# A change to a kernel

A Trainium2 kernel in Tile. Each change is traced through the code before it is run; then its result is given, and at the end why.

## The inputs

From the reference program:

~~~python
D_MODEL = 2048
BATCH = 1
SEQ = 256
DEPTH = 1
SSM_WIDTH = D_MODEL // 2
SSM_GROUP = 16
SSM_GROUPS = SSM_WIDTH // SSM_GROUP
SSM_STATE = 64
DT_MIN = 0.001
DT_MAX = 0.1
ATTN_HEADS = 8
HEAD_DIM = 128
ATTN_WIDTH = ATTN_HEADS * HEAD_DIM
MOBA_BLOCK = 256
MOBA_TOPK = 3
Q_BLOCK = 128
REL_BUCKETS = 32
REL_MAX_DIST = 128
D_FF = 4 * D_MODEL
N_MOD = 6
EPS = 1e-6
NEG_INF = -1e30
IN_WIDTH = SSM_WIDTH + 3 * ATTN_WIDTH + 2 * D_MODEL
kernel_name = "hybrid_s5_moba_gated_block"
_drawn_inputs = setup_inputs
def setup_inputs(seed: int = 0) -> dict:
    key = jax.random.key(seed)
    ks = jax.random.split(key, 24)
    f32 = jnp.float32
    nrm = lambda k, shape, s: jax.random.normal(k, shape, f32) * s
    n_idx = jnp.arange(SSM_STATE, dtype=f32)
    a_re = -0.5 + nrm(ks[4], (DEPTH, SSM_GROUPS, SSM_STATE), 0.01)
    a_im = math.pi * n_idx + nrm(ks[5], (DEPTH, SSM_GROUPS, SSM_STATE), 0.01)
    log_dt = jax.random.uniform(ks[6], (DEPTH, SSM_GROUPS), f32,
                                math.log(DT_MIN), math.log(DT_MAX))
    return {
        "x": nrm(ks[0], (BATCH, SEQ, D_MODEL), 1.0),
        "c": nrm(ks[1], (BATCH, D_MODEL), 1.0),
        "rel_bias": nrm(ks[2], (REL_BUCKETS, ATTN_HEADS), 0.5),
        "w_ada": nrm(ks[3], (DEPTH, D_MODEL, N_MOD * D_MODEL), 0.5 * D_MODEL ** -0.5),
        "b_ada": nrm(ks[7], (DEPTH, N_MOD * D_MODEL), 0.02),
        "norm_mix_g": 1.0 + nrm(ks[8], (DEPTH, D_MODEL), 0.02),
        "w_in": nrm(ks[9], (DEPTH, D_MODEL, IN_WIDTH), D_MODEL ** -0.5),
        "ssm_a_re": a_re,
        "ssm_a_im": a_im,
        "ssm_log_dt": log_dt,
        "ssm_b_re": nrm(ks[10], (DEPTH, SSM_GROUPS, SSM_STATE, SSM_GROUP), (2 * SSM_GROUP) ** -0.5),
        "ssm_b_im": nrm(ks[11], (DEPTH, SSM_GROUPS, SSM_STATE, SSM_GROUP), (2 * SSM_GROUP) ** -0.5),
        "ssm_c_re": nrm(ks[12], (DEPTH, SSM_GROUPS, SSM_GROUP, SSM_STATE), (2 * SSM_STATE) ** -0.5),
        "ssm_c_im": nrm(ks[13], (DEPTH, SSM_GROUPS, SSM_GROUP, SSM_STATE), (2 * SSM_STATE) ** -0.5),
        "ssm_d": nrm(ks[14], (DEPTH, SSM_WIDTH), 1.0),
        "w_glu": nrm(ks[15], (DEPTH, SSM_WIDTH, SSM_WIDTH), SSM_WIDTH ** -0.5),
        "b_glu": nrm(ks[16], (DEPTH, SSM_WIDTH), 0.02),
        "w_proj_ssm": nrm(ks[17], (DEPTH, SSM_WIDTH, D_MODEL), SSM_WIDTH ** -0.5),
        "w_proj_attn": nrm(ks[18], (DEPTH, ATTN_WIDTH, D_MODEL), ATTN_WIDTH ** -0.5),
        "w_out": nrm(ks[19], (DEPTH, D_MODEL, D_MODEL), D_MODEL ** -0.5),
        "norm_mlp_g": 1.0 + nrm(ks[20], (DEPTH, D_MODEL), 0.02),
        "w_ff1": nrm(ks[21], (DEPTH, D_MODEL, D_FF), D_MODEL ** -0.5),
        "w_ff2": nrm(ks[22], (DEPTH, D_FF, D_MODEL), D_FF ** -0.5),
        "norm_final_g": 1.0 + nrm(ks[23], (D_MODEL,), 0.02),
    }
def setup_inputs(seed=0):
    import zlib
    import numpy as np
    out = dict(_drawn_inputs(seed))
    spreads = {}
    factors = {'rel_bias': 3.412,
     'norm_mix_g': 8.0,
     'ssm_a_re': 64.0,
     'ssm_a_im': 64.0,
     'ssm_log_dt': 64.0,
     'ssm_b_re': 64.0,
     'ssm_b_im': 64.0,
     'ssm_c_re': 64.0,
     'ssm_c_im': 64.0,
     'w_glu': 2.732,
     'b_glu': 64.0,
     'norm_mlp_g': 6.184,
     'norm_final_g': 8.323}
    for name, (base, spread) in spreads.items():
        noise = np.random.default_rng([zlib.crc32(name.encode()), seed]).standard_normal(out[name].shape)
        drawn = base * np.exp(spread * noise) if base else spread * noise
        out[name] = __import__('jax').numpy.asarray(drawn.astype(out[name].dtype))
    for name, factor in factors.items():
        out[name] = (out[name] * factor).astype(out[name].dtype)
    return out
~~~

## The kernel

This version passes the check below. Parts that the changes do not touch are left out, as marked.

~~~python
import math
from contextlib import ExitStack, nullcontext
import numpy as np
import concourse.bacc as bacc
import concourse.bass as bass
import concourse.tile as tile
from concourse import mybir
from concourse.bass_utils import run_bass_kernel_spmd as _run
from concourse.masks import make_identity
F32 = mybir.dt.float32
F32R = mybir.dt.float32r
I32 = mybir.dt.int32
AF = mybir.ActivationFunctionType
OP = mybir.AluOpType
AX = mybir.AxisListType
P = 128
S = 256
D = 2048
KT = D // P
DFF = 8192
H = 8
# ... lines 22 to 69 left out
class Kern:
    def __init__(self, ctx, tc, a, out):
        self.tc, self.nc, self.a, self.out = tc, tc.nc, a, out
        e = ctx.enter_context
        self.cp = e(tc.tile_pool(name="cp", bufs=1))
        self.big = e(tc.tile_pool(name="big", bufs=1))
        self.wp = e(tc.tile_pool(name="wp", bufs=3))
# ... lines 77 to 79 left out
        self.early = True
        self.last = self.gate = self.hgate = self.agate = None
        self.gates = []
        self.pend = []
        self.tno = 0
        self.turn = None
# ... lines 86 to 93 stand in the diff
        return self.tc.high_priority(offset=HOT)
    def bank(self, name):
        return self.ps.tile([P, 512], F32, name=name, tag="mm", bufs=5)
    def four(self, name):
        if self.spare:
            self.spare = False
            banks = [self.bank(f"{name}0")] + [self.aux(f"{name}{b}") for b in range(1, 4)]
            with self.tc.high_priority(offset=OFF):
                for o in banks[1:] if self.cover else ():
                    self.nc.tensor.matmul(o, self.ah[:, 0, 0:P], self.a2[:, 0], start=True, stop=True)
# ... lines 104 to 110 left out
    def aux(self, name):
        return self.ps.tile([P, 512], F32, name=name, tag="ax", bufs=3)
    def tmp(self, name):
        return self.bank(name) if self.early else self.aux(name)
    def slot(self, tag, shape, dt=F32, name=None):
        return self.big.tile(shape, dt, name=name or tag, tag=tag, bufs=1)
    def after(self, ins=None):
        return self.tc.issue_after(ins.ins) if ins else nullcontext()
    def pin(self, ins):
        return self.tc.keep_in_program_order(ins)
    def idle(self, n, gate=None):
        o = self.unread[:, 0:P]
        for _ in range(n):
            with self.after(gate):
                self.nc.tensor.matmul(o, self.ones, self.ones, start=True, stop=True)
    def lane(self, name, jobs, rate, credit=0.0):
        self.lanes[name] = [list(jobs), rate, credit]
# ... lines 128 to 139 left out
    def load(self, src, kt, c0):
        w = self.wp.tile([P, 1024], F32, name="wraw", tag="wraw", bufs=7)
        if isinstance(kt, list):
            rows = src[kt[0] * P:(kt[0] + 2) * P, c0:c0 + 512].rearrange("(k p) c -> p k c", p=P)
            self.last = self.nc.sync.dma_start(w.rearrange("p (k c) -> p k c", k=2), rows)
        else:
# ... lines 146 to 153 stand in the diff
        return s
    def stream(self, src, kts, c0, homes=()):
        homes = list(homes)
        kts, nxt = list(kts), None
        for i, kt in enumerate(kts):
            with self.tc.high_priority(offset=OFF):
                w = nxt if nxt is not None else self.load(src, kt, c0)
                nxt = None
                home = homes.pop(0) if homes else None
                if home:
                    hi, lo = home
                else:
                    hi = self.wp.tile([P, 1024], F32R, name="whi", tag="whi", bufs=4)
                    lo = self.wp.tile([P, 1024], F32R, name="wlo", tag="wlo", bufs=4)
                self.gate, self.hgate = self.gates.pop(0) if self.gates else (None, None)
                self.tno += 1
                if self.pend and self.pend[0][0] <= self.tno - 2:
                    self.gate = self.pend.pop(0)[1]
# ... lines 172 to 179 stand in the diff
            self.step()
    def prime(self, *args):
        gen = self.stream(*args)
        self.primed = (next(gen), gen)
    def flow(self, *args):
        if self.primed:
            first, gen = self.primed
            self.primed = None
            yield first
# ... lines 189 to 191 left out
    def seeded(self, banks, seed):
        for o, d in zip(banks, seed or ()):
            with self.tc.high_priority(offset=OFF), self.after(self.seedgate):
                self.nc.scalar.copy(*d(o))
# ... lines 196 to 200 left out
        for banks in gen:
# ... lines 202 to 205 left out
    def gemm_n(self, *args, **kw):
        return self.run(self.steps_n(*args, **kw))
    def steps_t(self, src, kts, c0, xh, xl, koff=0, mid={}, homes=(), seed=None):
        nc = self.nc
        banks = self.four("pt")
        full = self.seeded(banks, seed)
        n = len(kts)
        for i, (kt, hi, lo) in enumerate(self.flow(src, kts, c0, homes)):
# ... lines 214 to 230 left out
    def gemm_d(self, src, kts, c0, x2):
        nc = self.nc
        banks = self.four("pd")
        pairs = self.pairs(list(kts))
        n = len(pairs)
        for i, (ks, hi, lo) in enumerate(self.stream(src, pairs, c0)):
            last = i == n - 1
# ... lines 238 to 250 left out
    def steps_n(self, src, kts, c0, xh, xl, koff=0, tail=1, mid={}, homes=(), seed=None):
        nc = self.nc
        banks = self.four("pn")
# ... lines 254 to 283 left out
    def ada_first(self, j, kt, done, home=None, gate=None):
# ... lines 285 to 287 left out
        def load(i):
            if home is None:
                w = st[i] = self.wp.tile([P, 1024], F32, name="wraw", tag="wraw", bufs=7)
            else:
                w = st[i] = home[i]
            with self.after(self.last):
                ld = nc.sync.dma_start(w, self.a["wan"][j, kt, i])
            if self.early or home is not None:
                self.last = ld
        def total(i):
            w = st.pop(i).rearrange("p (k n) -> p k n", k=8)
            if i == 0:
                st["p"] = self.aux("adap")
            p = st["p"][:, 0:P]
            with self.after(self.ss_last if self.early else gate):
                for k in range(8):
# ... lines 304 to 316 stand in the diff
        return ([(lambda i=i: load(i), lambda i=i: total(i)) for i in range(2)], fold, lambda: st["last"])
    def ada_job(self, vec, k0, n, done, ring=None):
        nc, v = self.nc, self.nc.vector
        pc = self.cp.tile([P, 2 * n], F32, name="pc", tag=f"pc{n}", bufs=3)
        st = {}
        def load(i):
            w = st[i] = ring.pop(0) if ring else self.wp.tile([P, 1024], F32, name="wraw", tag="wraw", bufs=7)
            r0 = vec * D + (k0 + i // 2) * P
            with self.after(self.last):
                ld = nc.sync.dma_start(w, self.a["wat"][r0:r0 + P, (i % 2) * 1024:(i % 2 + 1) * 1024])
            if self.early:
                self.last = ld
        def total(i):
            w = st.pop(i)
            with self.after(self.agate or (None if self.early else self.done[-1][0])):
                v.scalar_tensor_tensor(w, w, 1.0, self.cb[:, (i % 2) * 1024:(i % 2 + 1) * 1024], op0=OP.mult,
# ... lines 333 to 338 left out
    def shift_job(self, row, wb):
        nc, v = self.nc, self.nc.vector
        st = {}
        def load(i):
            w = st[i] = self.wp.tile([P, 1024], F32, name="wraw", tag="wraw", bufs=7)
            with self.after(self.last):
                nc.sync.dma_start(w, self.a["w1t"][i])
# ... lines 346 to 353 left out
    def ada_wide(self, vec, k0, n, done, ring):
        nc, v = self.nc, self.nc.vector
        pc = self.cp.tile([P, n], F32, name="pw", tag=f"pw{n}", bufs=3)
        st = {}
        def load(i):
            w = st[i] = ring.pop(0)
            r0 = vec * D + (k0 + i) * P
            for h in range(2):
                with self.after(self.last):
                    self.wide_ld = nc.sync.dma_start(w[:, h * 1024:(h + 1) * 1024],
                                                     self.a["wat"][r0:r0 + P, h * 1024:(h + 1) * 1024])
# ... lines 365 to 380 left out
    def ringed(self, units, free):
# ... lines 382 to 384 left out
        def first(some):
            for i in some:
                loads[i]()
# ... lines 388 to 393 left out
        for ld, total in units:
# ... lines 395 to 400 left out
    def ada_bcast(self, cols, dst, gate=None):
        p = self.aux("adab")
        for i in range(4):
            with self.after(gate):
                self.nc.tensor.transpose(p[:, i * P:(i + 1) * P], cols[:, i:i + 1].to_broadcast([P, P]), self.ident)
        self.nc.scalar.copy(dst, p)
    def col(self, name, n):
        return self.cp.tile([P, n], F32, name=name, tag=name)
    def consts(self):
        nc, a = self.nc, self.a
        self.mpos = self.col("mpos", 1)
        nc.gpsimd.memset(self.mpos, MAGIC)
        self.half = self.col("half", 1)
        nc.gpsimd.memset(self.half, 0.5)
        self.mneg = self.col("mneg", 1)
        nc.gpsimd.memset(self.mneg, -MAGIC)
# ... lines 417 to 434 stand in the diff
        self.bada = [self.cols[:, 40 + 16 * i:56 + 16 * i] for i in range(6)]
    def load_x(self):
        self.x = self.slot("X16", [P, 2, D], name="x")
        def piece(t, c):
            with self.after(None if self.early else self.last):
                self.nc.sync.dma_start(self.x[:, t, c], self.a["x"][0, t * P:(t + 1) * P, c])
        return [lambda t=t, c=c: piece(t, slice(c, c + 1024)) for c in (0, 1024) for t in range(2)]
    def rstd(self, ss, n, name):
# ... lines 443 to 446 left out
        nc.vector.tensor_scalar(v, ss, 1.0 / D, EPS, op0=OP.mult, op1=OP.add)
        self.sq_last = nc.scalar.activation(s, v, AF.Sqrt)
        nc.vector.reciprocal(s, s)
        nc.vector.scalar_tensor_tensor(t, s, -0.5, s, op0=OP.mult, op1=OP.mult)
        nc.vector.tensor_mul(t, t, v)
        self.rs_last = nc.vector.scalar_tensor_tensor(s, t, 1.5, s, op0=OP.add, op1=OP.mult)
        return s
    def norm1(self):
        nc, v = self.nc, self.nc.vector
        x = self.x
        p = self.aux("ss")
        jk = self.slot("S1", [P, 4, 4, S], name="junk")
        for i in range(4):
            with self.after(None if i else self.silu):
                self.squared = nc.scalar.activation(jk[:, i], x[:, 4 * i:4 * i + 4, :], AF.Square)
            v.tensor_add(jk[:, i, 0:2], jk[:, i, 0:2], jk[:, i, 2:4])
# ... lines 463 to 469 stand in the diff
        v.tensor_scalar(w, p[:, 0:S], 1.0 / D, EPS, op0=OP.mult, op1=OP.add)
        self.root = self.nc.scalar.activation(s, w, AF.Abs_reciprocal_sqrt)
        v.scalar_tensor_tensor(u, s, -0.5, s, op0=OP.mult, op1=OP.mult)
        v.tensor_mul(u, u, w)
        v.scalar_tensor_tensor(s, u, 1.5, s, op0=OP.add, op1=OP.mult)
    def scale1(self, k0, gate=None, n=2):
        x = self.x[:, k0:k0 + n, :]
        with self.after(gate):
            return self.nc.vector.tensor_mul(x, x, self.R[:, None, :].to_broadcast([P, n, S]))
    def make_h1(self, k0, A, B, n=2):
        nc = self.nc
        h = self.big.tile([P, 2, S], F32, name="htmp", tag="htmp", bufs=1)
        for k in range(n):
            kt = k0 + k
            nc.scalar.activation(h[:, k, :], self.x[:, kt, :], AF.Identity, scale=A[:, kt:kt + 1],
                                 bias=B[:, kt:kt + 1])
# ... lines 486 to 488 left out
        self.tt = self.slot("T", [P, 2, 1024], name="tt")
# ... lines 490 to 513 left out
    def bias_load(self):
# ... lines 515 to 517 left out
        for g in range(4):
            src = bass.AP(tensor=s.tensor, offset=s.offset + (P - 1 - 32 * g) * H,
# ... lines 520 to 542 left out
    def ssm_params(self):
        nc, a, v = self.nc, self.a, self.nc.vector
        tmp = lambda i: self.tz0[:, 1024 + 32 * i:1056 + 32 * i]
# ... lines 546 to 575 left out
    def ssm_params2(self):
        nc, v = self.nc, self.nc.vector
        r, mag, em1, are, aim, tmp = self.scan_in
        sh, sn = tmp(10), tmp(11)
# ... lines 580 to 616 left out
        self.cmp = self.slot("S5", [P, 4, 32, 16], name="cmp")
# ... lines 618 to 624 left out
        self.cc = self.slot("QT", [P, 2, 32, 4, 16], name="cc")
# ... lines 626 to 652 left out
    def ssm_build1(self, part):
# ... lines 654 to 658 left out
        A1, A2 = [(self.Are[:, k], self.Aim[:, k]) for k in range(2)]
# ... lines 660 to 666 left out
    def ssm_build2(self, i, b):
        nc = self.nc
        self.VT = self.bp.rearrange("p i j s c -> p i j (s c)")
        p = self.aux("trv")
        for k in range(4):
            nc.tensor.transpose(p[:, k * P:(k + 1) * P],
                                self.bp[:, i, 8 * b + 2 * k:8 * b + 2 * k + 2].rearrange("p j s c -> p (j s c)"),
                                self.ident)
        pv = p.rearrange("q (k h n) -> q h k n", h=2, n=64)
        for g, h in ((0, 0), (1, 1), (0, 1), (1, 0)):
            nc.scalar.copy(self.VT[64 * h:64 * h + 64, i, 8 * b + g:8 * b + 8:2, :], pv[64 * g:64 * g + 64, h])
    def ssm_build3(self, part):
        c = self.cc
        A1, A2 = [(self.Are[:, k], self.Aim[:, k]) for k in range(2)]
        if part == 0:
            return self.cmul(c[:, 0, :, 1], c[:, 1, :, 1], *A1, c[:, 0, :, 0], c[:, 1, :, 0], neg=True)
        else:
# ... lines 684 to 721 stand in the diff
                + sum([self.parts(self.ssm_build3, i) for i in (0, 1)], [])
                + [lambda i=i, b=b: self.ssm_build2(i, b) for i in range(2) for b in range(4)] + self.ssm_build4())
    def pairs(self, kts):
        return [kts[i:i + 2] for i in range(0, len(kts), 2)]
    def make_h(self, x, kts, A, B, gate=None, to=None):
        nc = self.nc
        self.h_lo = []
        ah, al = to or (self.ah, self.al)
        for ks in self.pairs(kts):
            p = self.tmp("trh")
            for k, kt in enumerate(ks):
                for t in range(2):
                    with self.after(gate):
                        nc.tensor.transpose(p[:, k * S + t * P:k * S + (t + 1) * P],
                                            x[:, t, kt * P:(kt + 1) * P], self.ident)
# ... lines 737 to 745 left out
    def attn1(self, h):
# ... lines 747 to 753 left out
        v.scalar_tensor_tensor(s[:, 0:128], p[:, 0:128], scale, self.tz[:, 128:256, h], op0=OP.mult, op1=OP.add)
        v.scalar_tensor_tensor(s[:, 128:384], p[:, 128:384], scale, self.tz[:, :, h], op0=OP.mult, op1=OP.add)
        st = self.cp.tile([P, 6], F32, name="ast", tag="ast", bufs=2)
        v.reduce_max(st[:, 0:1], s[:, 0:128], axis=AX.X, negate=True)
        v.reduce_max(st[:, 1:2], s[:, 128:384], axis=AX.X, negate=True)
        nc.scalar.activation(s[:, 0:128], s[:, 0:128], AF.Exp, bias=st[:, 0:1], accum_out=st[:, 2:3])
        nc.scalar.activation(s[:, 128:384], s[:, 128:384], AF.Exp, bias=st[:, 1:2], accum_out=st[:, 3:4])
# ... lines 761 to 763 left out
    def attn2(self, h):
        nc = self.nc
        s, pT = self.asc[:, h % 2, 0:384], self.asc[:, h % 2, 384:768]
# ... lines 767 to 773 stand in the diff
        p3 = self.aux("pav")
        hs = slice(h * P, (h + 1) * P)
        nc.tensor.matmul(p3[:, 0:S], self.v[:, 0, hs], pT[:, 0:S], start=True, stop=True)
        nc.tensor.matmul(p3[:, P:S], self.v[:, 1, hs], pT[:, S:384], start=False, stop=True,
                         skip_group_check=True)
        nc.scalar.copy(self.yatt[:, h, :], p3[:, 0:S])
# ... lines 780 to 810 left out
    def ssm_table(self, b):
        nc, v = self.nc, self.nc.vector
# ... lines 813 to 819 stand in the diff
        nc.scalar.activation(cs, cs, AF.Abs)
        nc.scalar.activation(cs, cs, AF.Sin, scale=-2.0 * math.pi, bias=self.hpi)
        return cs, sn
    def ssm_in(self, b, tabs):
# ... lines 824 to 826 left out
        cs, sn = self.cur = tabs.pop(b)
        pr, pi = self.aux("vr"), self.aux("vi")
        for i, p in ((0, pr), (1, pi)):
            for k in range(8):
                c = slice(k * 64, (k + 1) * 64)
                for h in range(2):
                    q = slice(64 * h, 64 * h + 64)
# ... lines 834 to 843 left out
    def ssm_scan(self, b):
        v = self.nc.vector
        cs, sn = self.cur
# ... lines 847 to 852 left out
        hi = lambda z: f(z)[:, :, 1:64]
# ... lines 854 to 874 left out
    def ssm_gelu(self):
        nc, v = self.nc, self.nc.vector
        for h in range(4):
            y = self.U2[:, h, :]
            t = self.big.tile([P, 512], F32, name="gt", tag="htmp", bufs=1)
            with self.after(self.done[-1][1]):
                nc.scalar.activation(t, y, AF.Square, scale=GELU_A)
            v.scalar_tensor_tensor(t, t, 1.0, y, op0=OP.add, op1=OP.mult)
            nc.scalar.activation(t, t, AF.Tanh, scale=GELU_B)
            nc.scalar.activation(t, t, AF.Identity, scale=0.5, bias=self.half)
            v.tensor_mul(y, t, y)
    def body(self):
        nc, a, v = self.nc, self.a, self.nc.vector
        with self.hot():
            self.s4 = self.slot("S4", [P, 2048], name="s4")
            self.tz0 = self.slot("T", [P, 2048], name="tz0")
            rc = self.tz0[:, 1408:1424]
            nc.scalar.dma_start(rc, a["ccol"])
            self.rows()
            self.ones = self.s4[:, 128:256]
            v.memset(self.ones, 1.0)
# ... lines 896 to 902 stand in the diff
            x = self.x = self.slot("X16", [P, KT, S], name="xt")
            for i in range(4):
                nc.sync.dma_start(x[:, 4 * i:4 * i + 4, :], a["xt"][:, 4 * i:4 * i + 4, :])
            self.cz = self.tz0[:, 1536:2048].rearrange("p (k m) -> p k m", k=KT)
            nc.gpsimd.memset(self.cz, 0.0)
            self.silu = nc.scalar.activation(rc, rc, AF.Silu)
            v.tensor_copy(self.cz[:, :, 0], rc)
            self.cb = self.col("cb", D)
        self.consts()
        A1, B1 = self.col("A1", KT), self.col("B1", KT)
        A2, B2 = self.col("A2", KT), self.col("B2", KT)
        def fin_scale(vec, A, g, k0, n):
            s = slice(k0, k0 + n)
            def f(acc):
                v.tensor_add(A[:, s], acc, self.bada[vec][:, s])
                v.scalar_tensor_tensor(A[:, s], A[:, s], 1.0, g()[:, s], op0=OP.add, op1=OP.mult)
# ... lines 919 to 921 left out
            def f(acc):
                self.shifted = v.tensor_add(B[:, s], acc, self.bada[vec][:, s])
            return f
        def mod1(k0, n, ring):
            return (self.ada_wide(1, k0, n, fin_scale(1, A1, lambda: self.gmix, k0, n), ring)
                    + self.ada_wide(0, k0, n, fin_shift(0, B1, k0, n), ring))
# ... lines 928 to 933 left out
        def modn(kt, home=None, gates=(None, None)):
            return (self.ada_first(1, kt, fin_scale(1, A1, lambda: self.gmix, kt, 1), home and home[0:2], gates[0]),
                    self.ada_first(0, kt, fin_shift(0, B1, kt, 1), home and home[2:4], gates[1]))
        win = a["w_in"][0]
# ... lines 938 to 977 stand in the diff
        homes = {1: regs[0:4], 2: regs[4:8]}
        sums, h2 = {}, []
        def fetch(kt, j):
            def f():
                with self.tc.high_priority(offset=OF1):
                    if j == 0:
                        sums[kt] = modn(kt, homes[kt])
                    for ld, tot in sums[kt][j][0]:
                        ld()
            return f
        def follow(kt):
            def f():
                with self.tc.high_priority(offset=OF1):
                    for units, fold, last in sums[kt]:
                        for ld, tot in units:
                            with self.after(self.mm):
                                tot()
            return f
        def third(i):
            def f():
                with self.tc.high_priority(offset=OF1):
                    if i == 0:
                        ring3 = [h.rearrange("p k c -> p (k c)") for h in h4]
                        sums[3] = (self.ada_wide(1, 3, 1, fin_scale(1, A1, lambda: self.gmix, 3, 1), ring3)
                                   + self.ada_wide(0, 3, 1, fin_shift(0, B1, 3, 1), ring3))
                    if i < 2:
                        sums[3][i][0]()
                        self.last = self.wide_ld
                    if i:
                        self.lead = h2[0][0] if i == 1 else self.done[-2][0]
                        sums[3][i - 1][1]()
                        self.lead = None
                    if i == 2:
                        self.make_h1(3, A1, B1, 1)
                        self.floor = self.done[-1][0]
                        self.gates = [(self.shifted, None), (self.floor, None)]
            return f
        def finish(kt):
            def f():
                with self.tc.high_priority(offset=OF1):
                    for units, fold, last in sums[kt]:
                        fold(sums[kt][1][2]())
                    self.make_h1(kt, A1, B1, 1)
                    self.force = self.adac
                    if kt == 1:
                        self.gates += [(None, None), (self.shifted, None)]
                    else:
                        h2.append(self.done[-1])
                        self.gates += [(self.shifted, None), h2[0]]
                        self.seedgate = h2[0][1]
            return f
        def params2():
            with self.after(self.done[-1][0]):
                self.ssm_params2()
        def both(*fs):
            return lambda: [f() for f in fs]
        self.early = False
# ... lines 1035 to 1046 left out
            def f(b):
                d, view = views(which, b)
                return lambda o: (view(o), d)
# ... lines 1050 to 1067 left out
            def f(acc):
                g1t[ch] = gcol(2, ch, acc)
# ... lines 1070 to 1080 left out
        def qkvu(u, after=None, spare=False, mid={}):
# ... lines 1082 to 1090 left out
            def f():
                self.make_h1(k0, A1, B1)
                self.hdone = self.done[-1]
                ready.append(k0)
                if k0 == 8:
                    self.lanes["ada"][1] = R2
                if k0 == 14:
                    self.lanes["ada"][1] = R3
                    self.lanes["ssm"][1] = SR2
# ... lines 1100 to 1104 left out
        nop = lambda: None
        units = []
        wide = [h[:, 2 * i:2 * i + 2, :].rearrange("p k c -> p (k c)") for h in (hv, hq) for i in range(2)]
        ring = wide * 6
        for k0 in range(4, KT, 2):
            units += mod1(k0, 2, ring) + [(None, hjob(k0))]
        free = {None: ((0, 1), (2,), (3,))}
        free.update({i: (i + 4,) for i in range(20)})
        def drain(n):
# ... lines 1114 to 1121 stand in the diff
        jobs = self.ringed(units, free)
        self.lane("ada", [nop] * 3 + jobs + late, R1)
        self.lane("ssm", [nop] * SL + self.ssm_builds(), 1.0)
        order = [(0, 0, 0), (1, 0, 0), (2, 0, 0), (3, 0, 0), (4, 0, 1), (3, 1, 1), (2, 1, 1), (1, 1, 1), (0, 1, 2),
                 (1, 2, 2), (2, 2, 2), (3, 2, 2), (4, 2, 3), (0, 3, 3), (3, 3, 3)]
        def duo(ua, ub, pattern, after, gate=None, early=None):
            gens = [(self.steps_n if u[0] in (2, 4) else self.steps_t)(*place(*u), self.ah, self.al,
                                                                     seed=seeds(u[0]) if u[1] else None)
                    for u in (ua, ub)]
# ... lines 1131 to 1141 stand in the diff
                    ended = False
                if i == 0:
                    todo -= 1
# ... lines 1145 to 1147 left out
            self.run2(gens[1])
            self.strict, self.seedgate = False, None
            self.prime(*place(*after))
# ... lines 1151 to 1160 stand in the diff
        duo(order[8], order[9], (0,) * 5 + (1,) * 2 + (0,) * 2 + (1,) * 2, order[10])
        self.lanes["ssm"][1] = SR1
        qkvu(order[10], order[11])
        qkvu(order[11], order[12], True)
# ... lines 1165 to 1176 stand in the diff
        qkvu((2, 3, 3), mid={4: lambda: self.lane("m", heads[:3], .75)})
        self.flush("m")
# ... lines 1179 to 1194 left out
        self.lane("m", heads[3:] + [start], RAT, 1.0)
        self.lanes["ada"][1] = RS0
        def to_ssm():
            self.flush("m")
            self.lane("m", bgl, RSS)
            self.lanes["ada"][1] = RS1
        for i in range(1, 4):
# ... lines 1202 to 1208 stand in the diff
        self.flush("m")
        self.lanes["ada"][1] = RS3
        def sig(t, q):
            d = t[:, q % 2, (q // 2) * 1024:(q // 2) * 1024 + 1024]
            with self.after(self.done[-1][1]):
                nc.scalar.activation(d, d, AF.Sigmoid)
        self.lane("sig", [lambda t=t, q=q: sig(t, q) for t in (gb, ga) for q in range(4)], 1.0)
# ... lines 1216 to 1219 left out
        def proj_attn(cg):
            banks = self.gemm_n(a["w_proj_attn"][0], range(8), cg * 1024, yh, yl)
# ... lines 1222 to 1229 left out
        sc4 = lambda z: z.rearrange("p k (c s) -> p k s c", s=4)
        self.gate, self.hgate = self.done[-4]
# ... lines 1232 to 1237 stand in the diff
        for b in range(4):
            t = sg[:, b]
            for k in range(2):
                nc.scalar.activation(t[:, k], banks[b][:, k * S:(k + 1) * S], AF.Sigmoid,
                                     bias=self.bglu[:, 2 * b + k:2 * b + k + 1])
            s = slice(2 * b, 2 * b + 2)
# ... lines 1244 to 1246 left out
        m2 = self.slot("A2", [P, 2, KT, S], F32R, name="mh")
        mh, ml = m2[:, 0], m2[:, 1]
        def turned(k0):
            p = self.aux("trm")
# ... lines 1251 to 1273 left out
        for cg in range(2):
# ... lines 1275 to 1284 left out
            with self.hot():
                for b in range(4):
                    t, c = b // 2, slice(cg * 1024 + (b % 2) * 512, cg * 1024 + (b % 2) * 512 + 512)
                    tmp = xs[:, t, c]
# ... lines 1289 to 1292 left out
        def scale2(c, act, gate):
            for t in range(2):
# ... lines 1295 to 1297 left out
                else:
                    with self.after(gate):
                        last = v.tensor_scalar(o, i_, rs2[:, t:t + 1], None, op0=OP.mult)
# ... lines 1301 to 1309 left out
        self.gates = [(None, None)] * 4 + [(s1, self.sq_last)] * 2
# ... lines 1311 to 1331 left out
            def f(acc):
                row = g2d[0, ch * 512:(ch + 1) * 512]
                nc.gpsimd.dma_start(row.rearrange("(k p) -> p k", p=P), gcol(5, ch, acc))
                if ch == 3:
                    nc.gpsimd.dma_start(g2b, g2d.to_broadcast([P, D]))
# ... lines 1337 to 1340 left out
        def square(g, f, t, b):
            last = self.done[-1][1]
# ... lines 1343 to 1353 left out
        def ff1(g, k0=0, part=None):
# ... lines 1355 to 1374 left out
        def final(t):
# ... lines 1376 to 1389 left out
            for c in (3, 0, 2, 1):
                cc = slice(c * 512, (c + 1) * 512)
# ... lines 1392 to 1484 left out
        for i, g in enumerate((1, 0, 2, 3, 4, 5, 6, 7)):
# ... lines 1486 to 1493 left out
            if g == 3:
                gfb = self.slot("S5", [P, D], name="gfb")
                nc.gpsimd.dma_start(gfb, a["norm_final_g"].rearrange("(o d) -> o d", o=1).to_broadcast([P, D]))
# ... lines 1497 to 1499 left out
        with self.after(self.done[-1][1]):
            nc.scalar.activation(self.col("dum2", 1), self.eps, AF.Sqrt)
        ff2(7)
_INS = ["x", "c", "rel_bias", "w_in", "w_glu", "w_proj_ssm", "w_proj_attn", "w_out", "w_ff1", "w_ff2", "norm_final_g"]
def _layouts(i):
    f = lambda n: np.asarray(i[n])[0]
# ... lines 1506 to 1512 stand in the diff
    return {"xt": f("x").T.reshape(KT, P, S).transpose(1, 0, 2), "wat": f("w_ada").T,
            "pack": np.concatenate(cols + spar).T,
            "ccol": f("c").reshape(KT, P).T,
            "wan": np.stack([f("w_ada")[:, j * D:j * D + 512].reshape(2, 8, P, 4, P).transpose(3, 0, 2, 1, 4)
                             .reshape(4, 2, P, 1024) for j in (0, 1)]),
            "w1t": f("w_ff1")[0:512, 0:1024].T.reshape(4, 2, P, 512).transpose(0, 2, 1, 3).reshape(4, P, 1024),
            "bt": np.stack(b, 1), "ct": np.stack(c, 1)}
def kernel(**inputs):
    nc = bacc.Bacc("TRN2", target_bir_lowering=False, num_devices=1, dynamic_dma_scratch_size=4096)
    arrays, aps = {}, {}
    host = {n: np.ascontiguousarray(inputs[n]) for n in _INS}
    host.update({n: np.ascontiguousarray(z) for n, z in _layouts(inputs).items()})
# ... lines 1525 to 1534 left out
~~~

## The check

Each version is built for the chip and then run in the instruction-level simulator with its race detector on. The run must end, and the outputs must be finite and agree with the reference within bounds. A version can fail by a data race, a semaphore race, a deadlock, NaN or inf, wrong values, a read of memory that it has not written, or a refusal by the build. The simulator fills memory that was never written with NaN and refuses most reads of bytes that still belong to an earlier tile. Tile gives a tile its slot at its first write; tiles of one tag take their slots in the order in which the code first writes them, while other ready work may be reordered; a deadlock over slots is found when the kernel is built. The race detector takes semaphore waits and drains, with what follows from them, as order. Queue order serves between TensorE's matmuls and transposes, except in the row-tile case below; on another engine it does not order a compute instruction's write after an earlier compute instruction's read, whatever the distance. It also counts as data races, when nothing orders them, two engines on one PSUM bank and 32-partition quadrant, reads included; two matmuls from different row tiles of one tiling mode into one bank and quadrant; and two Pool instructions in which different Q7 cores both read or both write the same 16 partitions, the cores being counted from each operand's start partition. A wait on an engine's compute instruction covers its earlier compute instructions. Most reads of SBUF or PSUM bytes last written under another tensor's name are refused, padding included.

## Change 1, to the kernel above

~~~diff
--- before.py
+++ after.py
@@ -86,8 +86,8 @@
         self.done = []
         self.want = lambda kt: None
         self.primed = self.floor = self.force = None
-        self.spare = self.strict = False
-        self.look = 0
+        self.look = self.spare = self.strict = False
+        self.halve = False
         self.cover = True
         self.lead = self.seedgate = None
     def hot(self):
@@ -146,8 +146,11 @@
             self.last = self.nc.sync.dma_start(w, src[kt * P:(kt + 1) * P, c0:c0 + 1024])
         return w
     def split(self, hi, lo, src):
+        cuts = [slice(0, 512), slice(512, 1024)] if self.halve else [slice(None)]
+        self.halve = False
         with self.after(self.hgate):
-            h = self.nc.scalar.copy(hi, src)
+            for c in cuts:
+                h = self.nc.scalar.copy(hi[:, c], src[:, c])
         with self.after(self.gate):
             s = self.nc.vector.tensor_sub(lo, src, hi.bitcast(F32))
         self.done.append((s, h))
@@ -172,8 +175,7 @@
                 self.split(hi, lo, w)
                 self.gate = self.hgate = None
                 if self.look and i + 1 < len(kts):
-                    nxt = self.load(src, kts[i + 1], c0)
-                    self.look &= 2
+                    self.look, nxt = False, self.load(src, kts[i + 1], c0)
             if not isinstance(kt, list):
                 self.want(kt)
             yield kt, hi, lo
@@ -304,13 +306,12 @@
                     q = 32 * (k % 4)
                     m = nc.tensor.matmul(p[q:q + 32, :], self.cz[:, 8 * i + k, :], w[:, k, :], start=i == 0 and k < 4,
                                      stop=i == 1 and k > 3, tile_position=(0, q), skip_group_check=True)
-            self.adap_m = m
             if i == 1:
                 acc = self.s4[:, 512 + P * n:640 + P * n]
                 self.acopy = nc.scalar.copy(acc, p)
                 st["acc"], st["last"] = acc, m
         def fold(gate=None):
-            pc = self.tmp("adac")
+            pc = self.aux("adac")
             with self.after(gate):
                 self.adac = nc.tensor.matmul(pc[:, 0:1], st["acc"], self.ones[:, 0:1], start=True, stop=True)
             done(pc[:, 0:1])
@@ -417,18 +418,16 @@
         self.hpi = self.col("hpi", 1)
         nc.gpsimd.memset(self.hpi, math.pi / 2)
         v = nc.vector
-        self.rmask = self.col("rmask", 4)
-        v.reduce_sum(self.rmask, self.ident.rearrange("p (h s c) -> p s h c", h=2, c=16), axis=AX.XY)
-        self.id2 = self.col("id2", 64)
-        v.tensor_add(self.id2, self.ident[:, 0:64], self.ident[:, 64:128])
+        self.id16 = self.col("id16", 16)
+        v.reduce_sum(self.id16, self.ident.rearrange("p (g c) -> p c g", c=16), axis=AX.X)
         self.cvec = self.col("cvec", 64)
         nc.gpsimd.iota(self.cvec, pattern=[[1, 64]], base=-32, channel_multiplier=0,
                        allow_small_or_imprecise_dtypes=True)
     def rows(self):
-        self.pack = self.col("pack", 264)
+        self.pack = self.col("pack", 248)
         self.nc.scalar.dma_start(self.pack, self.a["pack"])
         self.cols, self.spar = self.pack[:, 0:136], self.pack[:, 136:232]
-        self.d2 = self.pack[:, 232:264]
+        self.d3 = self.pack[:, 232:248]
         self.gmix = self.cols[:, 0:16]
         self.gmlp = self.cols[:, 16:32]
         self.bglu = self.cols[:, 32:40]
@@ -463,7 +462,7 @@
             for k in range(2):
                 m = nc.tensor.matmul(p[:, 0:S], self.ones, jk[:, i, k], start=i + k == 0, stop=i + k == 4)
             if i < 2:
-                self.spread(i, m)
+                self.spread(0, m, 2 * i, 2)
         self.ss_last = m
         s = self.R = self.col("R", S)
         w, u = self.tz0[:, 0:S], self.tz0[:, S:2 * S]
@@ -684,38 +683,35 @@
             return self.cmul(c[:, 0, :, 2:4], c[:, 1, :, 2:4], *A2, c[:, 0, :, 0:2], c[:, 1, :, 0:2], neg=True)
     def ssm_build4(self):
         nc, v = self.nc, self.nc.vector
-        def diag():
+        def first():
+            rl = self.rl = self.cmp[:, 0:2].rearrange("p i j c -> p (i j c)").rearrange("p (j n) -> p j n", n=64)
             self.RT = self.slot("RT", [P, 32, 64], name="rt")
+            nc.gpsimd.memset(self.RT, 0.0)
             with self.after(self.done[-1][0]):
-                v.tensor_mul(self.RT, self.id2[:, None, :].to_broadcast([P, 32, 64]),
-                             self.d2[:, :, None].to_broadcast([P, 32, 64]))
-        def spread(b):
-            nr = self.tt[:, b % 2].rearrange("p (i j s c) -> p i j s c", i=2, s=4, c=16)
-            for i in range(2):
-                nc.scalar.copy(nr[:, i], self.cmp[:, 2 + i, 8 * b:8 * b + 8, None, :].to_broadcast([P, 8, 4, 16]))
+                v.tensor_mul(rl[:, :, 0:16], self.id16[:, None, :].to_broadcast([P, 16, 16]),
+                             self.d3[:, :, None].to_broadcast([P, 16, 16]))
         def block(b):
-            nr = self.tt[:, b % 2].rearrange("p (i j s c) -> p i j s c", i=2, s=4, c=16)
-            js = slice(8 * b, 8 * b + 8)
             p = self.aux("rk")
-            for k in range(8):
+            pv = p[:, 0:256].rearrange("q (k n) -> q k n", n=64)
+            for k in range(4):
                 for i in range(2):
-                    for h in range(2):
-                        q = slice(64 * h, 64 * h + 64)
-                        nc.tensor.matmul(p[q, k * 64:(k + 1) * 64], nr[q, i, k].rearrange("p s c -> p (s c)"),
-                                         self.cc[q, i, 8 * b + k].rearrange("p s c -> p (s c)"),
-                                         start=i == 0, stop=i == 1)
-            pv = p.rearrange("q (k n) -> q k n", n=64)
+                    for odd in range(2):
+                        for h in range(2):
+                            q, j = slice(64 * h, 64 * h + 64), 8 * b + 2 * k + odd
+                            o = slice(64 * h + 32 * odd, 64 * h + 32 * odd + 32)
+                            nc.tensor.matmul(pv[o, k], self.cmp[q, 2 + i, j - odd:j - odd + 2].rearrange("p j c -> p (j c)"),
+                                             self.cc[q, i, j].rearrange("p s c -> p (s c)"),
+                                             start=i == 0, stop=i == 1)
+            js, rl = slice(4 * b, 4 * b + 4), self.rl
+            nc.scalar.copy(rl[:, js, 16:64], pv[:, :, 16:64])
+            v.tensor_add(rl[:, js, 0:16], rl[:, js, 0:16], pv[:, :, 0:16])
+        return [first] + [lambda b=b: block(b) for b in range(4)]
+    def ssm_lag(self):
+        for h in range(2):
             for s in range(4):
-                o = self.RT[:, js, 16 * s:64]
-                v.scalar_tensor_tensor(o, pv[:, :, 0:64 - 16 * s], self.rmask[:, s:s + 1], o, op0=OP.mult, op1=OP.add)
-        def first():
-            diag()
-            spread(0)
-        def rest(b):
-            if b < 3:
-                spread(b + 1)
-            block(b)
-        return [first] + [lambda b=b: rest(b) for b in range(4)]
+                for odd in range(2):
+                    o, i = 64 * h + 16 * s, 64 * h + 48 * odd
+                    self.nc.gpsimd.dma_start(self.RT[o:o + 16, odd::2, 16 * s:64], self.rl[i:i + 16, :, 0:64 - 16 * s])
     def ssm_builds(self):
         return ([self.bias_prep, self.ssm_load_bc] + [lambda: None] * 3 + [self.bias_write]
                 + sum([self.parts(self.ssm_build1, i) for i in range(4)], []) + [self.ssm_cc]
@@ -767,7 +763,7 @@
         p2 = self.aux("ptr")
         for i in range(3):
             nc.tensor.transpose(p2[:, i * P:(i + 1) * P], s[:, i * P:(i + 1) * P], self.ident)
-        nc.scalar.copy(pT, p2[:, 0:384])
+        self.turned_p = nc.scalar.copy(pT, p2[:, 0:384])
     def attn3(self, h):
         nc = self.nc
         pT = self.asc[:, h % 2, 384:768]
@@ -813,7 +809,8 @@
         cs, sn = self.tbl[:, b % 2, 0], self.tbl[:, b % 2, 1]
         v.tensor_mul(sn.rearrange("p (k c) -> p k c", c=64), self.cvec[:, None, :].to_broadcast([P, 8, 64]),
                      self.g[:, b::4, None].to_broadcast([P, 8, 64]))
-        nc.scalar.activation(cs, sn, AF.Identity, bias=self.mpos)
+        with self.after(None if b else self.turned_p):
+            nc.scalar.activation(cs, sn, AF.Identity, bias=self.mpos)
         nc.scalar.activation(cs, cs, AF.Identity, bias=self.mneg)
         v.tensor_sub(cs, sn, cs)
         nc.scalar.activation(sn, cs, AF.Sin, scale=SIN2PI)
@@ -896,7 +893,7 @@
             self.eps = self.col("epsc", 1)
             v.memset(self.eps, EPS)
             self.unread = self.bank("unread")
-            self.idle(9)
+            self.idle(14)
             self.ident = self.col("ident", P)
             make_identity(nc, self.ident)
             nc.scalar.activation(self.col("dum0", 1), self.eps, AF.Silu)
@@ -938,40 +935,47 @@
         self.ssm_params()
         with self.tc.high_priority(offset=OF1):
             spread = [self.bank(f"adab{i}") for i in range(4)]
-            def spread_c(b, gate):
-                for k in range(4 * b, 4 * b + 4):
+            def spread_c(b, gate, k0=0, n=4):
+                for k in range(4 * b + k0, 4 * b + k0 + n):
                     with self.after(gate):
-                        nc.tensor.matmul(spread[b][:, (k % 4) * P:(k % 4 + 1) * P],
-                                         rc[:, k:k + 1].to_broadcast([P, P]), self.ident, start=True, stop=True)
+                        m = nc.tensor.matmul(spread[b][:, (k % 4) * P:(k % 4 + 1) * P],
+                                             rc[:, k:k + 1].to_broadcast([P, P]), self.ident, start=True, stop=True)
+                return m
+            def spread_out(b, gate):
+                with self.after(gate):
+                    nc.scalar.copy(self.cb[:, b * 512:(b + 1) * 512], spread[b])
             self.spread = spread_c
             self.norm1()
-            def spread_out(b):
-                with self.after(self.root):
-                    nc.scalar.copy(self.cb[:, b * 512:(b + 1) * 512], spread[b])
-            for b in range(2):
-                spread_out(b)
+            spread_out(0, self.root)
             a2 = self.slot("A2", [P, KT, 2, S], F32R, name="ah")
             self.ah, self.al, self.a2 = a2[:, :, 0], a2[:, :, 1], a2
             parts0 = modn(0)
             for units, fold, last in parts0:
                 for ld, tot in units:
                     ld()
-            for n, (ld, tot) in enumerate(parts0[0][0] + parts0[1][0]):
+            (ua, fold_a, last_a), (ub, fold_b, last_b) = parts0
+            for ld, tot in ua:
                 tot()
-                if n == 2:
-                    spread_c(2, self.adap_m)
-            for units, fold, last in parts0:
-                fold(parts0[1][2]())
-            spread_c(3, self.adac)
+            self.ss_last = spread_c(1, last_a())
+            fold_a(None)
+            spread_out(1, self.acopy)
             scaled = self.scale1(0, n=1)
             h = self.big.tile([P, 2, S], F32, name="htmp", tag="htmp", bufs=1)[:, 0]
-            v.tensor_scalar(h, x[:, 0], A1[:, 0:1], B1[:, 0:1], op0=OP.mult, op1=OP.add)
-            hc = v.tensor_copy(self.ah[:, 0], h)
-            h0 = (v.tensor_sub(self.al[:, 0], h, self.ah[:, 0].bitcast(F32)), hc)
+            v.tensor_scalar(h, x[:, 0], A1[:, 0:1], None, op0=OP.mult)
+            for ld, tot in ub:
+                tot()
+            spread_c(2, last_b(), 0, 2)
+            fold_b(None)
+            spread_c(2, self.adac, 2, 2)
+            spread_c(3, self.adac)
+            hc = v.tensor_scalar(self.ah[:, 0], h, B1[:, 0:1], None, op0=OP.add)
+            h0 = (v.scalar_tensor_tensor(self.al[:, 0], h, B1[:, 0:1], self.ah[:, 0].bitcast(F32), op0=OP.add,
+                                         op1=OP.subtract), hc)
             self.done.append(h0)
+            for b in (2, 3):
+                spread_out(b, self.acopy)
             self.gates = [(h0[0], self.acopy), h0]
-            for b in range(2, 4):
-                spread_out(b)
+            self.halve = True
         hv, hq = [self.slot(n, [P, 4, 1024], name="ahm") for n in ("VT", "QT")]
         h4 = [self.slot(n, [P, 2, 1024], name="ahs") for n in ("RT", "S5")]
         regs = [h[:, i, :] for h in (hv, hq) for i in range(4)]
@@ -1114,8 +1118,8 @@
             while len(ready) < n:
                 self.lanes["ada"][0].pop(0)()
         self.drain = drain
-        self.lane("second", [nop, both(fetch(1, 0), params2), both(fetch(1, 1), follow(1)), finish(1),
-                              both(fetch(2, 0), fetch(2, 1), follow(2), finish(2)), third(0), third(1),
+        self.lane("second", [nop, params2, fetch(1, 0), both(fetch(1, 1), follow(1)),
+                              both(finish(1), fetch(2, 0), fetch(2, 1), follow(2), finish(2)), third(0), third(1),
                               third(2)], 1.0)
         self.lane("xr", [lambda: self.scale1(1, self.done[-1][0], 3)]
                   + [lambda k0=k0: self.scale1(k0, self.done[-1][0]) for k0 in range(4, KT, 2)], 2.0)
@@ -1131,11 +1135,11 @@
             self.strict = True
             banks, todo, ended = [None, None], pattern.count(0), False
             for n, i in enumerate(pattern):
-                if n == early:
-                    self.look = 1
                 if i and banks[1] is None:
                     self.spare = True
                     self.seedgate = gate and gate()
+                if n == early:
+                    self.look = True
                 banks[i] = next(gens[i])
                 if ended:
                     evac(ua[0], banks[0], ua[1])
@@ -1151,10 +1155,9 @@
             evac(ub[0], banks[1], ub[1])
         for u, after in zip(order[:3], order[1:4]):
             qkvu(u, after)
-        self.look = 1
+        self.look = True
         qkvu(order[3], order[4])
         duo(order[4], order[5], (0, 0, 0, 1, 1, 0, 1), order[6], lambda: h2[0][1], 4)
-        self.look = 2
         self.cover = False
         qkvu(order[6], order[7])
         qkvu(order[7], order[8], True)
@@ -1165,12 +1168,12 @@
         duo(order[12], order[13], (0,) * 8 + (1,) * 4 + (0,) * 4 + (1,) * 4, order[14])
         qkvu(order[14])
         self.want = lambda kt: None
-        self.look = 0
         self.hop_in()
         qkvu((1, 3, 3), (2, 3, 3))
         self.flush("ssm")
         self.lanes["ada"][1] = R4
         self.bias_load()
+        self.ssm_lag()
         ga = self.ga
         self.asc = ga[:, :, 1024:1792]
         heads = self.attn_jobs()
@@ -1202,7 +1205,7 @@
             if i > 1:
                 self.lanes["ada"][1] = (RSM, RS2)[i - 2]
             dst, c0 = ((ga, 4096), (ga, 5120), (gb, 6144), (gb, 7168))[i]
-            banks = self.gemm_n(win, range(KT), c0, self.ah, self.al, mid={10: to_ssm} if i == 1 else {})
+            banks = self.gemm_n(win, range(KT), c0, self.ah, self.al, mid={8: to_ssm} if i == 1 else {})
             for b in range(4):
                 c = (i % 2) * 1024 + (b % 2) * 512
                 nc.scalar.copy(dst[:, b // 2, c:c + 512], banks[b])
@@ -1232,6 +1235,7 @@
         for k in range(4):
             self.split(sc4(yy[:, 0, 2 * k:2 * k + 2]), sc4(yy[:, 1, 2 * k:2 * k + 2]), yT[:, 2 * k:2 * k + 2])
         self.gate = self.hgate = None
+        self.gates = [(None, None), self.done[-1]]
         banks = self.gemm_t(a["w_glu"][0], range(8), 0, yy[:, 0], yy[:, 1])
         gg = self.slot("QT", [P, 2, 8, S], F32R, name="gg")
         sg = self.slot("S5", [P, 4, 2, S], name="sg")
@@ -1506,7 +1510,8 @@
     cols = [f("norm_mix_g").reshape(16, P), f("norm_mlp_g").reshape(16, P), f("b_glu").reshape(8, P),
             f("b_ada").reshape(96, P)]
     rep2 = lambda z: np.repeat(z.reshape(32, 2), 64, axis=1)
-    d = np.broadcast_to(f("ssm_d").reshape(32, 2, 1, 16), (32, 2, 4, 16)).reshape(32, P)
+    d = f("ssm_d").reshape(16, 2, 2, 1, 16).transpose(0, 2, 1, 3, 4)
+    d = np.broadcast_to(d, (16, 2, 2, 2, 16)).reshape(16, P)
     spar = [f("ssm_a_re").reshape(32, P), f("ssm_a_im").reshape(32, P), rep2(f("ssm_log_dt")), d]
     b = [f("ssm_b_" + s).reshape(32, 2, 64, 16).transpose(1, 2, 0, 3).reshape(P, 32, 16) for s in ("re", "im")]
     c = [f("ssm_c_" + s).reshape(32, 2, 16, 64).transpose(1, 3, 0, 2).reshape(P, 32, 16) for s in ("re", "im")]
~~~

### Trace

1. Hunks in order.
 - `__init__`: `look` becomes a boolean, `halve` is new.
 - `split`: the scalar copy may be cut in two column halves.
 - `stream`: `look` is consumed once.
 - `ada_first`: `adap_m` goes, and `adac` moves to tag "ax" (3 banks).
 - `consts`/`rows`: `id16` replaces `rmask` and `id2`; `pack` has 248 columns, with `d3`.
 - `norm1`: bank 0 is spread in two halves.
 - `ssm_build4`: `rl` sits in `cmp[:, 0:2]`, and 32-column matmuls are used. New `ssm_lag` issues 16 DMAs from `rl` to `RT`.
 - `attn2`/`ssm_table`: issue gate `turned_p`.
 - `body`: `idle(14)`, reordered start, lane "second" regrouped, `look` sites, `ssm_lag` call, `mid` 8, gates before `w_glu`.
 - `_layouts`: `d` is 16 rows.

2. `split`: the flag is set just before the streaming starts, so the first split has `hi`, `lo`, `w` of [P, 1024]. Its copies cover 0:512 and 512:1024, all the columns that `tensor_sub` reads. Later calls use `slice(None)`, which is also legal on the 4-D `sc4` views. The stored `h` is the later copy. Complete.

3. `stream`: can a looked-ahead tile be lost? `self.look, nxt = False, self.load(...)` runs only if `i + 1 < len(kts)`, and the next trip takes `nxt`. In `duo` the other generator may load in between, but "wraw" has 7 buffers and the held tile costs one. No cycle appears.

4. PSUM at the start. Tag "mm" holds `unread` and `adab0..3`: 5 of 5. Formerly `adac` took this tag too; now it takes "ax". First writes there: `ss`, `adap` (a), `adac` (a), `adap` (b), `adac` (b). `ss` is released by `v.tensor_scalar(w, p[:, 0:S]...)`, which does not depend on the fourth. `adap` (a) is released by `self.acopy`, which does not depend on the fifth. Each release is by earlier code, so there is no slot cycle among these.

5. Spread of c. `norm1` with i=0 gives k 0,1; with i=1, k 2,3; all of bank 0 is then written before `spread_out(0, self.root)`. Bank 1: `spread_c(1, last_a())` gives k 4..7. Bank 2: k 8,9 then 10,11. Bank 3: k 12..15. Each copy comes after its four matmuls, and all 2048 columns of `cb` are written. Each matmul is a closed group on its own columns; the PSUM page of the Trainium skill says `first_mm` clears bits and not data, so earlier columns stay.

6. First h tile. `fold_a` writes A1[:, 0] before `h = x*A1`; `fold_b` writes B1[:, 0] before `ah = h + B1`. `al = (h + B1) - ah` has in0 `h` and in1 `ah`, both SBUF from partition 0. Same arithmetic as before. `last_a` is the third tuple member, a callable. `ss_last` becomes a TensorE instruction already traced, so the gate points backwards.

7. Lane "second". Is `ah` for kt 1 written before its matmul is traced? From the `duo` patterns, chunk lengths are 1, 3, 4, 8: `(4,0,1)` has 4 zeros, `(0,1,2)` 7, `(4,2,3)` 12. Tiles t0..t3 are kt 0 of four units; t4 is kt 0 and t5 kt 1 of order[4]. If each resumption runs one job, jobs before t5 are nop, params2, fetch(1,0), fetch/follow, and `both(finish(1), ... finish(2))`. Thus `make_h1(1)` and `make_h1(2)` precede t5. Then pattern (0,0,0,1,1,0,1): before t9 (kt 3) three more steps have run, reaching `third(2)` with `make_h1(3)`. The count fits exactly, and the lane keeps its 8 entries. `finish(1)` still precedes `follow(2)`, so `s4` accumulators keep their order.

8. `d3` and `id16`. `id16[p, c]` is 1 where p % 16 == c. Pack columns: 16+16+8+96 = 136, then 32+32+32+16 = 112, total 248. The reshape (16,2,2,1,16) indexes (pair, odd, h, c), since j = 2·pair+odd and group = 2j+h. Transposed and broadcast, partition 64h+32·odd+16r+c carries the D of (pair, odd, h, c). Rows 64h+c (odd 0) and 64h+48+c (odd 1) hold the wanted values.

9. `block`, b=0, k=0. Stationary `cmp[q, 2+i, 0:2]` is [64, 32], moving `cc[q, i, j]` is [64, 64], output 32 partitions at 0, 32, 64, 96 by (h, odd). Useful rows: odd 0 gives 64h..+15, odd 1 gives the second 16 of 64h+32, i.e. 64h+48..63. Last trip b=3, k=3: j up to 31, pair slice 30:32, in range. Each quadrant sees start at i=0 then stop at i=1 for one k before the next k. Row tile 0 writes quadrants 0,1 and row tile 64 writes 2,3, so no two row tiles meet in a bank and quadrant. All 128 partitions × 256 columns are written before the scalar copy and vector add, and the vector add has one PSUM input.

10. Would the 32-wide output at partition 96, with K=64 and no `tile_position`, be refused? `ada_first` passes it explicitly for (0, q). The TensorE page of the Trainium skill allows starts 0/32/64/96 and says the position follows the operands' starts. Nothing printed shows the builder failing to derive it, yet this stays the likeliest build risk.

11. `ssm_lag` against the old code. Old: rows 64h+16s+c, columns 16s+n get K[c, n], n < 64-16s, plus the diagonal D. New: destination `RT[o:o+16, odd::2, 16*s:64]` with o=64h+16s is [16, 16, 64-16s]; source `rl[i:i+16, :, 0:64-16s]` has the same shape, with i=64h+48·odd. The diagonal is at n=c in `rl`. For s=3, 16 columns; for s=0, 64. The left part comes from `memset(self.RT, 0.0)`. Same contents. The 16-partition starts belong to DMAs, not to compute operands.

12. Who owns `rl`? It stays under the name `cmp` in slot S5: 2·32·16 = 1024 floats = 16·64. `first` writes 0:16, `block` writes 16:64 for pairs 4b..4b+3, so all of it is written before the DMAs. `flush("ssm")` precedes `ssm_lag()`. Printed S5 takers, `sg` and `gfb`, come later. Whether a left-out line takes S5 or still needs `cmp[:, 0:2]` is not shown. Order of memset, DMAs and later reads comes from tile tracking.

13. `turned_p` exists once `attn2` has run; heads[:3] are in a lane flushed before `start`, though the call of `ssm_table(0)` is left out. The `w_glu` gates, `mid` 8 and `idle(14)` alter only timing; `unread` is write-only.

14. The forecast is a pass. The riskiest new access is the read of `rl` by the `ssm_lag` DMAs, closed by `self.flush("ssm")` with the full writes of step 12. Next is the untold tile position at partition 96; hidden S5 use follows.

Verdict before the run: it passes the check (chance of passing: 70 in 100).

### Result

The version passed the check.

## Why change 1 passed

A near version read memory that it had not written, or went out of bounds:

~~~text
RuntimeError: Attempt to read data for sbuf tensor cb_107 (id: 13) accessed memory that's partially uninitialized
~~~

From that version to this one:

~~~diff
--- before.py
+++ after.py
@@ -973,4 +973,6 @@
                                          op1=OP.subtract), hc)
             self.done.append(h0)
+            for b in (2, 3):
+                spread_out(b, self.acopy)
             self.gates = [(h0[0], self.acopy), h0]
             self.halve = True
~~~

The weakest place is the reordered start. `spread_out` no longer runs in two loops: bank 0 is copied by `spread_out(0, self.root)`, bank 1 by `spread_out(1, self.acopy)`, and banks 2 and 3 only by the late loop `for b in (2, 3):` with `spread_out(b, self.acopy)`. Each call writes 512 columns of `cb`, so the first two cover 0:1024 and the loop covers 1024:2048.

The near version lacks exactly that loop. Its message says that a read of `cb_107` met memory that is partially uninitialized, which fits a tile with its lower half written and its upper half still NaN. The message does not name the reader; likely it is a sum of the `ada_wide` kind.

The rule, from the check's statement and the message, is that every byte that such a sum reads must have been written, and last under the tile's own name. Here the matmuls fill the sources first: `spread_c(2, last_b(), 0, 2)`, `spread_c(2, self.adac, 2, 2)` and `spread_c(3, self.adac)` are traced before the copies, making four 128-column pieces per bank. The gate `self.acopy` only places the copies on the scalar queue; Tile's tracking of `spread[b]` and `cb` orders the data.

On a chip. No chip run of this version is shown, and a pass in the simulator leaves that open.

The trace in hindsight. One sentence is wrong: step 12 names `sg` and `gfb` as the printed takers of S5, but `h4` also takes S5, under the name `ahs`, and `third` uses it as a ring. The other steps hold as far as the printed code shows. Step 5 decided it: it counted all sixteen pieces and all 2048 columns of `cb`, though it did not quote the `for b in (2, 3):` loop that completes them, and step 14 ranked the `rl` DMAs as the riskiest access instead.

The result settles the build doubt of step 10 about the 32-partition outputs without `tile_position`, and the doubt of step 12 about a left-out taker of S5 or reader of `cmp[:, 0:2]`, as far as this check goes. Step 12 rested on left-out lines for that, step 13 for the call of `ssm_table(0)`, and step 7 on a supposed one lane job per resumption.

To carry over. When a loop that copies PSUM banks into one SBUF tile is broken up and moved, add up the column ranges of all remaining copies against the widest later read, and check that each bank's matmuls are traced before its copy.
